# A change to a kernel

A Trainium2 kernel in raw Bass. Each change is traced through the code before it is run; then its result is given, and at the end why.

## The inputs

From the reference program:

~~~python
D_MODEL = 2048
BATCH = 1
SEQ = 256
DEPTH = 1
MEM_LEN = 256
MIX_W = D_MODEL
LRU_W = MIX_W // 4
LRU_BLOCKS = 4
LRU_CONV = 4
LRU_C = 8.0
ML_W = 3 * MIX_W // 8
ML_HEADS = 4
ML_DH = ML_W // ML_HEADS
ML_QKV_BLOCK = 4
ML_CONV = 4
ML_CHUNK = 128
MO_W = MIX_W - LRU_W - ML_W
MO_HEADS = 6
MO_DH = MO_W // MO_HEADS
MOBA_BLOCK = 256
MOBA_TOPK = 3
MOBA_Q_CHUNK = 16
XA_HEADS = 4
XA_DH = 128
XA_W = XA_HEADS * XA_DH
RMS_EPS = 1e-6
LN_EPS = 1e-5
NEG_INF = -1e30
SPLIT_SIZES = (LRU_W, LRU_W, ML_W, ML_W, ML_W, ML_HEADS, ML_HEADS, MO_W, MO_W, MO_W, MO_W)
IN_COLS = sum(SPLIT_SIZES)
SPLIT_POINTS = tuple(int(v) for v in np.cumsum(SPLIT_SIZES)[:-1])
DEPTH_2 = 2
GRID_W = 64
CTX_LEN = 256
N_MIXERS = 2
N_POOL_LAYERS = (DEPTH_2 + N_MIXERS - 1) // N_MIXERS
N_MLA_LAYERS = DEPTH_2 // N_MIXERS
POOL_WIDTH = D_MODEL
POOL_GROUPS = 4
POOL_GROUP_DIM = POOL_WIDTH // POOL_GROUPS
POOL_WINDOWS = (2, 4, 8, 16)
MLA_HEADS = 16
Q_LORA_RANK = 512
KV_LORA_RANK = 512
Q_BLOCK = 128
def setup_inputs(seed=0):
    out = dict(first_inputs(seed))
    for name, value in second_inputs(seed + 1).items():
        if name != "x":
            out[name + "_2"] = value
    return out
def setup_inputs(seed=0):
    import zlib
    import numpy as np
    out = dict(_drawn_inputs(seed))
    spreads = {}
    factors = {'mix_norm_g': 2.87,
     'lru_ba': 8.0,
     'lru_bx': 8.0,
     'ml_conv_b': 5.031,
     'ml_bi': 64.0,
     'ml_norm_g': 7.864,
     'xa_norm_g': 8.0,
     'mem_norm_g': 8.0,
     'ada_b_2': 3.274,
     'pool_b_grp_2': 8.0,
     'mla_q_norm_2': 3.429}
    for name, (base, spread) in spreads.items():
        noise = np.random.default_rng([zlib.crc32(name.encode()), seed]).standard_normal(out[name].shape)
        drawn = base * np.exp(spread * noise) if base else spread * noise
        out[name] = jnp.asarray(drawn.astype(out[name].dtype))
    for name, factor in factors.items():
        out[name] = (out[name] * factor).astype(out[name].dtype)
    return out
~~~

## The kernel

This version passes the check below. Parts that the changes do not touch are left out, as marked.

~~~python
from contextlib import ExitStack
import numpy as np
import concourse.bass as bass
from concourse import mybir
F32 = mybir.dt.float32
F32R = mybir.dt.float32r
ACT = mybir.ActivationFunctionType
ALU = mybir.AluOpType
AX = mybir.AxisListType
P = 128
T = 256
D = 2048
KD = D // P
GW = 512
# ... lines 15 to 40 left out
def plan(steps):
# ... lines 42 to 45 left out
    for p in steps:
        p.chunk0, p.tile0 = chunk, tile
        p.freed = "act" if p.kind in ("copy1", "copy2", "grp", "gain1", "gain2") else "dve"
        p.free0 = count[p.freed]
# ... lines 50 to 87 left out
    of = {
        "mem_g": a["mem_norm_g"][0], "mix_g": a["mix_norm_g"][0], "c": a["c_2"][0], "c_ctx": a["c_ctx_2"],
        "lru_conv_w": a["lru_conv_w"][0], "xa_g": a["xa_norm_g"][0], "final_g": a["final_norm_g"],
        "pre0": a["pre_norm_2"][0], "ada_b0": a["ada_b_2"][0], "ada_b1": a["ada_b_2"][1], "pre1": a["pre_norm_2"][1],
        "post0": a["post_norm_2"][0], "post1": a["post_norm_2"][1], "pool_b": a["pool_b_grp_2"][0],
        "pool_s": a["pool_scale_2"][0], "ml_conv_w": a["ml_conv_w"][0], "ml_conv_b": a["ml_conv_b"][0],
# ... lines 94 to 103 left out
LX, LZ, U, O, Z, G = 40, 44, 48, 54, 60, 66
# ... lines 105 to 116 left out
    def inc(self, ins, *key):
        self.done += 1
        assert self.order[key] == self.done, (key, self.order[key], self.done)
        ins.then_inc(self.sem, 1)
        if self.chain:
            self.chain.wait_ge(self.sem, self.done)
    def wait(self, eng, *key):
        eng.wait_ge(self.sem, self.order[key])
def build(nc, a, out):
# ... lines 126 to 131 left out
    win_b = Product("win_b", w_in, 4, 1, 3, 1, "root1", dest=LX + 24, col0=6 * GW)
    win_c = Product("win_c", w_in, 4, 6, 4, 1, "root1", dest=MIXED, col0=3336, banks=4)
    mixa = Product("mixa", w_out, 2, 4, 4, 1, "add1", half=1, dest=0, korder=[0, 1], banks=2)
    mixo = Product("mixo", w_out, 2, 4, 4, 1, "add1", half=1, dest=0, korder=[2, 3], banks=2)
    xq = Product("xq", wq, 4, 1, 4, 1, "root1", dest=40, banks=5)
    xo = Product("xo", wo, 1, 4, 4, 1, "add1", src="ps", dest=0, banks=6)
# ... lines 138 to 153 left out
    mo = Product("mo", mw_out, 4, 4, 2, 1, "token", width=GW, banks=4)
    pool_chain = [pu[3], pu[2], pg[3], pu[1], pg[2], pu[0], pg[1], pgate[3], pg[0], pgate[2], pgate[1], pgate[0], po]
    products = [kv, win_a, win_b, win_c, mixa, mixo, xq, xo] + pool_chain + [cq, mg01, mg2, ckv, kr, mg3]
    for j in range(8):
        products += [uq[j], ukv[j]]
    products += [mo]
# ... lines 160 to 163 left out
    SPARSE = {win_c: {divmod(c, 4): 2 for c in range(1, 24, 2)},
              mixa: {key: 2 for key in ((0, 0), (0, 1), (1, 1), (2, 0), (2, 1), (3, 1))},
              mixo: {(i, 1): 2 for i in range(4)},
              xq: {(0, 1): 2, (0, 3): 2}, xo: {(1, 0): 2, (3, 0): 2}}
# ... lines 168 to 179 left out
    with ctx:
# ... lines 181 to 189 left out
        BIG = sb("big", [P, NB, T])
# ... lines 191 to 208 left out
        ident = sb("ident", [P, P])
# ... lines 210 to 216 left out
        PB = [ctx.enter_context(nc.psum_tensor(f"bank{i}", [P, 512], F32)) for i in range(8)]
        raw_ready = [[sem(f"raw_ready{n}{h}") for h in range(2)] for n in range(2)]
        hi_ready, lo_ready, chunk_done, tile_done = sem("hi_ready"), sem("lo_ready"), sem("chunk_done"), sem("tile_done")
        dve_freed, act_freed = sem("bank_freed_dve"), sem("bank_freed_act")
# ... lines 221 to 226 left out
        freed = {"dve": dve_freed, "act": act_freed}
        ident_in, blocks_in, mask_in, vec_in = [sem(n + "_in") for n in ("ident", "blockmask", "mlmask", "vectors")]
# ... lines 229 to 278 left out
        def act_high(act, p, i, j):
            c = p.chunk0 + p.chunks * i + j
            slot = c % 2
            for h in range(2):
# ... lines 283 to 286 left out
                for view in packed(p):
                    ins = nc.scalar.activation(view(HI[:, slot, ks, :], False), view(RAW[:, slot, ks, :], True), ACT.Copy)
# ... lines 289 to 324 left out
        def act_evac(act, p, i, only=None):
            for n in range(p.tiles) if only is None else [only]:
                if p.kind == "copy1":
                    wait_tile(act, p, i, n)
                    nc.scalar.activation(dest_ap(p, i, n), PB[p.bank[i, n]][:, 0:T], ACT.Copy).then_inc(act_freed, 1)
                elif p.kind == "copy2":
# ... lines 331 to 338 left out
                    nc.scalar.activation(d, src, ACT.Copy).then_inc(act_freed, 1)
# ... lines 340 to 346 left out
                elif p.kind == "gain2":
# ... lines 348 to 351 left out
                    for q in range(2):
                        nc.scalar.activation(d[:, q * T:(q + 1) * T], bank[:, q * T:(q + 1) * T], ACT.Copy,
# ... lines 354 to 367 left out
        def dve_evac(dve, p, i, only=None):
            for n in range(p.tiles) if only is None else [only]:
                d = dest_ap(p, i, n)
                if p.kind == "sum1":
                    wait_tile(dve, p, i, n)
                    both = PB[p.bank[i, n]][:, :].rearrange("p (s t) -> p t s", s=2)
                    nc.vector.tensor_reduce(d, both, AX.X, ALU.add).then_inc(dve_freed, 1)
                if p.kind == "gate1":
                    dve.wait_ge(gate_ready, p.gate0 + p.tiles * i + n + 1)
                    nc.vector.tensor_tensor(d, d, PB[p.bank[i, n]][:, 0:T], ALU.mult).then_inc(dve_freed, 1)
                elif p.kind == "add1":
                    wait_tile(dve, p, i, n | 1 if p.banks == 2 else n)
                    nc.vector.tensor_tensor(d, own_half(p, PB[p.bank[i, n]], n), d, ALU.add).then_inc(dve_freed, 1)
                elif p.kind == "root1":
                    wait_tile(dve, p, i, n)
                    nc.vector.tensor_tensor(d, PB[p.bank[i, n]][:, 0:T], RM if p is kv else RST[:, :], ALU.mult).then_inc(dve_freed, 1)
                elif p.kind == "latent1":
# ... lines 385 to 387 left out
                    nc.vector.tensor_tensor(d, bank[:, 0:T], RX, ALU.mult).then_inc(dve_freed, 1)
                elif p.kind == "gate2":
                    dve.wait_ge(gate_ready, p.gate0 + n + 1)
                    nc.vector.tensor_tensor(GT(p, n), GT(p, n), PB[p.bank[i, n]][:, :], ALU.mult).then_inc(dve_freed, 1)
                    dve.wait_ge(dve_freed, p.free0 + n + 1)
# ... lines 393 to 416 left out
        def dve_strip_columns(dve):
# ... lines 418 to 423 left out
            nc.vector.tensor_tensor(SUM4[:, :], ident[:, 0:24], ident[:, 32:56], ALU.add).then_inc(strip_columns, 1)
            for n in range(2):
                dve.wait_ge(strip_columns, 4 + n)
                nc.vector.tensor_tensor(SUM4[:, :], SUM4[:, :], ident[:, 64 + 32 * n:88 + 32 * n], ALU.add).then_inc(strip_columns, 1)
# ... lines 428 to 460 left out
        def act_rows(act, turn):
# ... lines 462 to 465 left out
            nc.scalar.activation(ROWS[turn][0:rows_, :], PB[4][0:rows_, :], ACT.Copy).then_inc(rows_moved, 1)
# ... lines 467 to 591 left out
        PRIMED = {"front": [win_c], "cross": [xo]}
# ... lines 593 to 595 left out
        def prime(eng, name, split):
            for p in PRIMED.get(name, []):
                split(eng, p, 0, 0)
# ... lines 599 to 638 left out
        def row_diagonal(diag, sums, h):
            return nc.vector.tensor_scalar(diag[:, h * P:(h + 1) * P], ident[:, :], sums[:, h:h + 1], None, ALU.mult)
# ... lines 641 to 647 left out
        def act_norm_high(act, n, first=0, last=None):
            for k in range(first, n["nk"] if last is None else last):
                act.wait_ge(hf_ready, n["hf0"] + k + 1)
                if n["shift"] is None:
                    nc.scalar.activation(n["dst"](k, 0), hf_tile(n, k), ACT.Copy).then_inc(xh_ready, 1)
# ... lines 653 to 712 left out
        def pe_front(pe):
# ... lines 714 to 736 left out
            pe_product(pe, win_b)
        def act_front(act):
            s = nc.scalar.activation
            act.dma_start(PV[:, :], a["vectors"]).then_inc(vec_in, 16)
            act.dma_start(ident[:, :], a["ident"]).then_inc(ident_in, 16)
# ... lines 742 to 746 left out
            def channels_high(half, t0, gain, q, loaded, name):
                act.wait_ge(loaded[q], 16)
                for k in range(4):
                    ins = s(operand_of(half, q, 0)[:, k, :], tile(t0 + 4 * q + k), ACT.Copy,
# ... lines 751 to 791 left out
            act_product(act, win_b, last=False)
            act_high(act, win_c, 0, 0)
        def dve_front(dve):
# ... lines 795 to 853 left out
            dve_product(dve, win_b, former=win_a)
            dve_low(dve, win_c, 0, 0)
            dve_evac(dve, win_b, 0)
            dve_strip_columns(dve)
        def sp_front(sp):
# ... lines 859 to 872 left out
            sp_product(sp, win_b)
# ... lines 874 to 912 left out
        lru_tap = steps("lru_tap_act", [("c3", b) for b in range(4)])
# ... lines 914 to 989 left out
        order = [("ml", 6), ("lru", 4), ("mo", 6), ("xo", 4), ("pp3", 4), ("pp2", 4), ("pp1", 4), ("pp0", 4), ("py3", 4), ("py2", 4), ("py1", 4), ("py0", 4)]
# ... lines 991 to 994 left out
        def act_split(act, name, k, src, dst):
            nc.scalar.activation(dst, src, ACT.Copy).then_inc(split_hi, 1)
# ... lines 997 to 1010 left out
        fg_in, sel_in, lw_in = sem("forget_rows_in"), sem("sel_in"), sem("lru_w_in")
# ... lines 1012 to 1067 left out
        def pe_mgates(pe):
# ... lines 1069 to 1071 left out
            for q in range(6):
                ins = pe.transpose(PB[7][:, 4 * q:4 * q + 4], QR(q), ident[0:4, 0:4])
# ... lines 1074 to 1099 left out
        def act_projected(act, i):
            s = nc.scalar.activation
            mp_pe.wait(act, "q", i)
            mp_act.inc(s(QTT(i), PB[5][:, 0:T], ACT.Copy), "q", i)
            mp_pe.wait(act, "k", i)
            mp_act.inc(s(tile(KT + i), PB[6][:, 0:T], ACT.Copy, scale=DH ** -0.5), "k", i)
            mp_act.inc(s(KTV[:, i * P:(i + 1) * P], PB[6][:, T:T + P], ACT.Copy, scale=DH ** -0.5), "kt", i)
            mp_pe.wait(act, "v", i)
            mp_act.inc(s(VTV[:, :, i * P:(i + 1) * P], PB[7][:, 0:T].rearrange("p (c f) -> p c f", c=2), ACT.Copy), "v", i)
# ... lines 1109 to 1113 left out
        def act_gate_copy(act, i):
            og_pe.wait(act, "o", i | 1)
            og_so.inc(nc.scalar.activation(SOV[:, :, i * P:(i + 1) * P], gate_bank(i).rearrange("p (c f) -> p c f", c=2),
                                           ACT.Copy), "so", i)
# ... lines 1118 to 1130 left out
        def pe_out_gate(pe, i):
# ... lines 1132 to 1134 left out
            for c in range(2):
                ins = pe.transpose(gate_bank(i)[:, c * P:(c + 1) * P], tile(O + i)[:, c * P:(c + 1) * P], ident[:, :])
# ... lines 1137 to 1212 left out
        def act_states(act, h):
            mh_pe.wait(act, "cs", h)
            for n, (t, r0, r1, off) in enumerate(segs(h)):
                ins = nc.scalar.activation(CS[r0:r1, t, :], PB[CS_BANK[h]][r0:r1, 256 * n:256 * n + 193], ACT.Copy)
# ... lines 1217 to 1253 left out
            v, st = nc.vector, mh_norm
            h, c = units[u]
            hn = HNV[:, c, DH * h:DH * (h + 1)]
            mh_act.wait(dve, "std", u)
            st.inc(v.reciprocal(MV_(u)[:, 1:2], MV_(u)[:, 1:2]), "rs", u)
            st.wait(dve, "rs", u)
            st.inc(v.tensor_scalar(hn, hn, MV_(u)[:, 0:1], MV_(u)[:, 1:2], ALU.subtract, ALU.mult), "hn", u)
        mf_act = steps("mf_act", [("z", i) for i in range(6)])
        mf_dve = steps("mf_dve", [("z", i) for i in range(6)] + [("y", i) for i in range(6)])
        mf_pe = steps("mf_pe", [("t", i) for i in range(6)])
        def finish_bank(i):
            return PB[5 + i // 2][:, (i % 2) * T:(i % 2 + 1) * T]
        def dve_finish(dve, i):
            mf_pe.wait(dve, "t", i | 1)
            mf_dve.inc(nc.vector.scalar_tensor_tensor(tile(Z + i), finish_bank(i), V["ml_g"][:, i:i + 1], tile(Z + i),
                                                      ALU.mult, ALU.mult), "y", i)
        def pe_finish(pe, i):
            mh_norm.wait(pe, "hn", 7)
            for c in range(2):
                ins = pe.transpose(finish_bank(i)[:, c * P:(c + 1) * P], HNV[:, c, i * P:(i + 1) * P], ident[:, :])
            mf_pe.inc(ins, "t", i)
        def pe_beside(pe, c):
            if c == 1:
                pe.wait_ge(lw_in, 32)
                pe_lru(pe, 0)
                pe_lru(pe, 1)
            elif c == 2:
                pe_lru(pe, 2)
                pe_lru(pe, 3)
                pe_out_gate(pe, 0)
                pe_out_gate(pe, 1)
            elif c == 3:
                for i in range(2, 6):
                    pe_out_gate(pe, i)
            elif 5 <= c <= 10:
                pe_project(pe, c - 5)
            elif c == 11:
                pe_mgates(pe)
            elif c == 12:
                for h in range(3):
                    pe_states(pe, h)
            elif c == 13:
                pe_states(pe, 3)
                pe_scores(pe, 0)
                pe_scores(pe, 1)
            elif 14 <= c <= 17:
                u = 2 * (c - 14)
                pe_values(pe, u)
                pe_values(pe, u + 1)
                if u < 6:
                    pe_scores(pe, u + 2)
                    pe_scores(pe, u + 3)
            elif c == 19:
                for i in range(6):
                    pe_finish(pe, i)
# ... lines 1309 to 1314 stand in the diff
                lru_act.inc(s(sp4, V["lru_lambda"], ACT.Abs), "abs")
                lru_act.inc(s(sp4, sp4, ACT.Exp, scale=-1.0), "exp")
                for i in range(3):
                    act_out_gate(act, i)
                act_ml_tap(act, 0)
            elif c == 1:
                for i in range(1, 6):
                    act_ml_tap(act, i)
                act_high(act, win_c, 0, 2)
                for i in range(3, 6):
                    act_out_gate(act, i)
                mg_dve.wait(act, "f")
                mg_act.inc(s(rY, rF, ACT.Abs), "abs")
                mg_act.inc(s(rY, rY, ACT.Exp, scale=-1.0), "exp")
            elif c in (2, 3):
                act_lru_gates(act, 2 * c - 4)
                act_lru_gates(act, 2 * c - 3)
            elif c == 4:
                for i in range(6):
                    act_gate_copy(act, i)
                for i in range(5):
                    act_silu(act, i)
            elif c == 5:
                act_silu(act, 5)
            elif 6 <= c <= 11:
                act_projected(act, c - 6)
                if c == 8:
                    for i in range(6):
                        mf_act.inc(s(tile(O + i), tile(Z + i), ACT.Sigmoid), "z", i)
                if c == 10:
                    act_rates(act)
                if c == 11:
                    act_lru_decay(act)
            elif c == 13:
                for h in range(4):
                    act_weights(act, h)
                for h in range(3):
                    act_states(act, h)
            elif c == 14:
                act_states(act, 3)
            elif c == 15:
                for b in range(4):
                    lru_dve.wait(act, "q2", b)
                    lru_act.inc(s(lq(b), lq(b), ACT.Sqrt), "sq", b)
            elif 16 <= c <= 19:
                act_spread(act, 2 * c - 32)
                if c == 18:
                    act_high(act, win_c, 4, 3)
                act_spread(act, 2 * c - 31)
            elif c == 22:
                lru_dve.wait(act, "y", 3)
                for i in range(6):
                    mf_dve.wait(act, "y", i)
                    act_split(act, "ml", i, tile(Z + i), XS[:, 4 + i, 0, T:2 * T])
                act.dma_start(DIST, a["dist"].rearrange("(q p) k -> p q k", p=P)).then_inc(dist_in, 16)
# ... lines 1370 to 1465 left out
        def act_middle(act):
# ... lines 1467 to 1476 left out
            act_high(act, mixo, 0, 0)
            act_moba(act, 8)
        def dve_middle(dve):
# ... lines 1480 to 1496 left out
            dve_low(dve, mixo, 0, 0)
# ... lines 1498 to 1525 left out
        def pe_cross_values(pe, n):
            if n:
                cr_act.wait(pe, "v", n - 1)
            for m in range(4):
                ins = pe.transpose(PB[7][:, m * P:(m + 1) * P], cr_v(2 * n + m // 2)[:, (m % 2) * P:(m % 2 + 1) * P], ident[:, :])
            cr_pe.inc(ins, "v", n)
        def act_cross_values(act, n):
            cr_pe.wait(act, "v", n)
            cr_act.inc(nc.scalar.activation(cr_two(n), PB[7][:, :], ACT.Copy), "v", n)
        def pe_cross(pe):
            def turn(h):
                cr_dve.wait(pe, "nr", h, 1)
                if h >= 2:
                    cr_act.wait(pe, "pt", h - 2)
                for kt in range(2):
                    for qt in range(2):
                        ins = pe.transpose(cr_turned(h)[:, kt * T + qt * P:kt * T + (qt + 1) * P],
                                           CL(h)[:, qt, kt * P:(kt + 1) * P], ident[:, :])
                cr_pe.inc(ins, "t", h)
            def output(h):
                cr_act.wait(pe, "pt", h)
                if h >= 2:
                    pe.wait_ge(split_lo, splits["xo"] + h - 1)
                for kt in range(2):
                    ins = pe.matmul(cr_out(h)[:, 0:T], cr_v(h)[:, kt * P:(kt + 1) * P], CP(h)[:, kt, :],
                                    start=kt == 0, stop=kt == 1)
                cr_pe.inc(ins, "o", h)
            for h in range(HEADS):
                pe.wait_ge(dve_freed, xq.free0 + h + 1)
                for qt in range(2):
                    ins = pe.matmul(cr_scores(h)[:, qt * T:(qt + 1) * T], cr_q(h)[:, qt * P:(qt + 1) * P], cr_k(h),
                                    start=True, stop=True, skip_group_check=True)
                cr_pe.inc(ins, "s", h)
            cr_act.wait(pe, "v", 1)
            turn(0)
            for h in range(HEADS):
                if h + 1 < HEADS:
                    turn(h + 1)
                output(h)
        def act_cross(act):
            s = nc.scalar.activation
            def exponentials(h):
                m = cr_stat(h)
                cr_dve.wait(act, "nm", h)
                if h >= 2:
                    cr_pe.wait(act, "t", h - 2)
                for qt in range(2):
                    cr_act.inc(s(CL(h)[:, qt, :], cr_scores(h)[:, qt * T:(qt + 1) * T], ACT.Exp, bias=m[:, qt:qt + 1], scale=scale_o,
                                 accum_out=m[:, 2 + qt:3 + qt]), "e", h, qt)
            def turned(h):
                cr_pe.wait(act, "t", h)
                if h >= 2:
                    cr_pe.wait(act, "o", h - 2)
                cr_act.inc(s(CP(h).rearrange("p a t -> p (a t)"), cr_turned(h)[:, :], ACT.Copy), "pt", h)
            def high(h):
                cr_pe.wait(act, "o", h)
                act_split(act, "xo", h, cr_out(h)[:, 0:T], cr_operand(h, 0))
            s(small[:, 63:64], EPS, ACT.Exp).then_inc(exp_table, 1)
            prime(act, "cross", act_high)
            exponentials(0)
            exponentials(1)
# ... lines 1587 to 1594 stand in the diff
            high(2)
            high(3)
        def dve_cross(dve):
            v, st = nc.vector, cr_dve
            def maxima(h):
                m = cr_stat(h)
                cr_pe.wait(dve, "s", h)
                st.inc(v.tensor_reduce(m[:, 0:2], cr_scores(h)[:, :].rearrange("p (q t) -> p q t", q=2), AX.X, ALU.max), "mx", h)
                st.inc(v.tensor_scalar(m[:, 0:2], m[:, 0:2], -scale_o, None, ALU.mult), "nm", h)
            def probs(h):
                m = cr_stat(h)
                cr_act.wait(dve, "e", h, 1)
                st.inc(v.reciprocal(m[:, 2:4], m[:, 2:4]), "rs", h)
                for qt in range(2):
                    st.inc(v.tensor_scalar(CL(h)[:, qt, :], CL(h)[:, qt, :], m[:, 2 + qt:3 + qt], None, ALU.mult), "nr", h, qt)
            def low(h):
# ... lines 1611 to 1625 stand in the diff
        mb_zz = steps("moba_z_dve", [("z", h) for h in range(6)])
        mb_pe = steps("moba_pe", [("v", 0), ("v", 1), ("s", 0), ("v", 2), ("s", 1), ("t", 0), ("s", 2), ("t", 1), ("o", 0),
                                  ("s", 3), ("t", 2), ("o", 1), ("s", 4), ("t", 3), ("o", 2), ("s", 5), ("t", 4), ("o", 3),
                                  ("t", 5), ("o", 4), ("o", 5)])
        mb_act = steps("moba_act", [("v", 0), ("v", 1), ("e", 0, 0), ("e", 0, 1), ("v", 2), ("pt", 0)]
                       + [x for h in range(1, 6) for x in (("e", h, 0), ("e", h, 1), ("pt", h))])
        mb_dve = steps("moba_dve", [x for h in range(6) for x in
                                    [("l", h), ("mx", h), ("nm", h)] + ([("o", h - 2)] if h >= 2 else [])
                                    + [("rs", h), ("nr", h, 0), ("nr", h, 1)]] + [("o", 4), ("o", 5)])
        ML = lambda h: BIG[:, 40 + 2 * (h % 2):42 + 2 * (h % 2), :]
        MP = lambda h: BIG[:, 44 + 2 * (h % 2):46 + 2 * (h % 2), :]
        mb_stat = lambda h: AST[:, 4 * (h % 2):4 * (h % 2) + 4]
        mo_operand = lambda h, part: XS[:, 10 + h, part, T:2 * T]
        def pe_moba(pe, c):
            def turn_values(n):
                if n == 2:
                    mb_act.wait(pe, "v", 1)
                for m in range(4):
                    ins = pe.transpose(PB[(6, 7, 7)[n]][:, m * P:(m + 1) * P],
                                       tile(MV[2 * n + m // 2])[:, (m % 2) * P:(m % 2 + 1) * P], ident[:, :])
                mb_pe.inc(ins, "v", n)
            def scores(h):
                if h:
                    mb_dve.wait(pe, "l", h - 1)
                for qt in range(2):
                    ins = pe.matmul(PB[5][:, qt * T:(qt + 1) * T], tile(MQ[h])[:, qt * P:(qt + 1) * P], tile(MK[h]),
                                    start=True, stop=True)
                mb_pe.inc(ins, "s", h)
            def turn_probs(h):
                mb_dve.wait(pe, "nr", h, 1)
                if h:
                    mb_act.wait(pe, "pt", h - 1)
                else:
                    mb_act.wait(pe, "v", 0)
                for kt in range(2):
                    for qt in range(2):
                        ins = pe.transpose(PB[6][:, kt * T + qt * P:kt * T + (qt + 1) * P],
                                           ML(h)[:, qt, kt * P:(kt + 1) * P], ident[:, :])
                mb_pe.inc(ins, "t", h)
            def output(h):
                mb_act.wait(pe, "pt", h)
                if h:
                    mb_dve.wait(pe, "o", h - 1)
                else:
                    mb_act.wait(pe, "v", 2)
                for kt in range(2):
                    ins = pe.matmul(PB[7][:, 0:T], tile(MV[h])[:, kt * P:(kt + 1) * P], MP(h)[:, kt, :],
                                    start=kt == 0, stop=kt == 1)
                mb_pe.inc(ins, "o", h)
            if c == 0:
                pe.wait_ge(dve_freed, win_c.free0 + 24)
                mf_dve.wait(pe, "y", 5)
                turn_values(0)
                turn_values(1)
                scores(0)
# ... lines 1681 to 1693 left out
        def act_moba(act, c):
            s = nc.scalar.activation
            def values(n):
                mb_pe.wait(act, "v", n)
                mb_act.inc(s(BIG[:, MV[2 * n]:MV[2 * n] + 2, :].rearrange("p a t -> p (a t)"), PB[(6, 7, 7)[n]][:, :], ACT.Copy),
                           "v", n)
            def exponentials(h):
                mb_dve.wait(act, "nm", h)
                if h >= 2:
                    mb_pe.wait(act, "t", h - 2)
                for qt in range(2):
                    mb_act.inc(s(ML(h)[:, qt, :], ML(h)[:, qt, :], ACT.Exp, bias=mb_stat(h)[:, qt:qt + 1], scale=scale_o,
                                 accum_out=mb_stat(h)[:, 2 + qt:3 + qt]), "e", h, qt)
            def probs(h):
                mb_pe.wait(act, "t", h)
                if h >= 2:
                    mb_pe.wait(act, "o", h - 2)
                mb_act.inc(s(MP(h).rearrange("p a t -> p (a t)"), PB[6][:, :], ACT.Copy), "pt", h)
            if c == 0:
                act.wait_ge(dve_freed, win_c.free0 + 24)
                for h in range(6):
                    mb_z.inc(s(tile(O + h), tile(MZ[h]), ACT.Sigmoid), "z", h)
            elif c == 1:
                values(0)
                values(1)
                exponentials(0)
            elif c == 2:
                values(2)
                probs(0)
                exponentials(1)
            elif c < 7:
                probs(c - 2)
                exponentials(c - 1)
            elif c == 7:
                probs(5)
                for h in range(4):
                    mb_dve.wait(act, "o", h)
                    act_split(act, "mo", h, tile(MZ[h]), mo_operand(h, 0))
            else:
                for h in (4, 5):
                    mb_dve.wait(act, "o", h)
                    act_split(act, "mo", h, tile(MZ[h]), mo_operand(h, 0))
        def dve_moba(dve, c):
# ... lines 1737 to 1745 left out
            def probs(h):
                mb_act.wait(dve, "e", h, 1)
                st.inc(v.reciprocal(mb_stat(h)[:, 2:4], mb_stat(h)[:, 2:4]), "rs", h)
                for qt in range(2):
                    st.inc(v.tensor_scalar(ML(h)[:, qt, :], ML(h)[:, qt, :], mb_stat(h)[:, 2 + qt:3 + qt], None, ALU.mult),
                           "nr", h, qt)
# ... lines 1752 to 1759 left out
            elif c < 7:
# ... lines 1761 to 1765 left out
                probs(c - 1)
            elif c == 7:
                output(4)
            else:
                for h in range(4):
                    dve_split(dve, "mo", h, tile(MZ[h]), mo_operand(h, 1), mo_operand(h, 0))
                output(5)
                for h in (4, 5):
                    dve_split(dve, "mo", h, tile(MZ[h]), mo_operand(h, 1), mo_operand(h, 0))
# ... lines 1775 to 1817 left out
        def pe_mixo(pe):
# ... lines 1819 to 1821 left out
            for c in range(8):
                i, j = divmod(c, 2)
                if c < 2:
                    pe.wait_ge(split_lo, splits["mo"] + (2, 6)[c])
                pe_chunk(pe, mixo, i, j, slab_after(mixo, i, j))
# ... lines 1827 to 1840 left out
        def act_mixo(act):
            s = nc.scalar.activation
            def operand(i):
                for n in range(4):
                    k = 4 * i + n
                    act.wait_ge(dve_freed, mixo.free0 + k + 1)
                    mix_act.inc(s(XS[:, k, 0, 0:T], tile(k), ACT.Copy, scale=V["xa_g"][:, k:k + 1]), "h", k)
# ... lines 1848 to 1850 left out
            act.wait_ge(split_lo, splits["mo"] + 6)
# ... lines 1852 to 1855 left out
            for c in range(8):
                i, j = divmod(c, 2)
                if c:
                    act_high(act, mixo, i, j)
# ... lines 1860 to 1868 left out
            for j in range(4):
# ... lines 1870 to 1872 left out
                if j == 1:
                    act.wait_ge(chunk_done, 2 * (mixo.chunk0 + 8))
# ... lines 1875 to 1883 left out
        def dve_mixo(dve):
# ... lines 1885 to 1893 left out
            for c in range(8):
                i, j = divmod(c, 2)
                if c:
                    dve_low(dve, mixo, i, j)
                if i and j == 0:
                    dve_evac(dve, mixo, i - 1)
                if i and j == 1:
                    operand(i - 1)
                dve_ada(dve, mixo, i, j)
            for j in range(4):
                dve_low(dve, xq, 0, j)
                if j == 0:
# ... lines 1906 to 1910 left out
                    dve_evac(dve, mixo, 3)
# ... lines 1912 to 1930 left out
        def pe_xo(pe):
# ... lines 1932 to 1934 left out
            pe.wait_ge(split_lo, splits["xo"] + 4)
            for i in range(4):
                pe_chunk(pe, xo, i, 0, slab_after(xo, i, 0))
# ... lines 1938 to 1951 left out
        def act_xo(act):
            def squares(i):
                for n in range(4):
                    k = 4 * i + n
                    act.wait_ge(dve_freed, xo.free0 + k + 1)
# ... lines 1957 to 1960 left out
            for i in range(4):
                if unprimed(xo, i, 0):
                    act_high(act, xo, i, 0)
# ... lines 1964 to 1975 left out
        def dve_xo(dve):
# ... lines 1977 to 1979 left out
            for i in range(4):
                if unprimed(xo, i, 0):
                    dve_low(dve, xo, i, 0)
                if i == 1:
                    dve_operand(dve, norms["pre0c"], 12, 16)
                if i:
                    dve_evac(dve, xo, i - 1)
                    fold(i - 1)
                dve_ada(dve, xo, i, 0)
            dve_low(dve, pu[3], 0, 0)
            dve_evac(dve, xo, 3)
# ... lines 1991 to 2016 left out
        def dve_pool(dve, g, n):
            v, st = nc.vector, pool_dve
            w, left = 2 ** (g + 1), 2 ** g
            dve.wait_ge(act_freed, pu[g].free0 + n + 1)
# ... lines 2021 to 2253 left out
        def act_po_latents(act):
            po_dve.wait(act, "s", 11)
            for n in range(4):
                k, d = 12 + n, dest_ap(po, 3, n)
                po_pe.wait(act, "x", n // 2)
                nc.scalar.activation(d[:, 0:T], po_region(0, n), ACT.Copy, scale=MODS[:, 4, k:k + 1])
                po_act.inc(nc.scalar.activation(tile(72 + n), po_region(0, n), ACT.Square), "x", n)
        def act_po_context(act, n):
            k, d = 12 + n, dest_ap(po, 3, n)
            wait_tile(act, po, 3, n | 1)
            nc.scalar.activation(d[:, T:2 * T], po_region(1, n), ACT.Copy, scale=MODS[:, 5, k:k + 1])
# ... lines 2265 to 2269 left out
        def dve_po_context_sums(dve):
            for n in range(4):
                dve.wait_ge(act_freed, po.free0 + 12 + n + 1)
# ... lines 2273 to 2275 left out
        def act_shift_columns(act, k0, k1):
# ... lines 2277 to 2279 left out
            nc.scalar.activation(out_, shift, ACT.Copy).then_inc(shift_high, 1)
# ... lines 2281 to 2284 left out
        def act_raw_operand(act, g):
            post_dve.wait(act, "x", g)
            for k in range(4 * (3 - g), 4 * (3 - g) + 4):
                nc.scalar.activation(XS[:, k, 0, 0:T], tile(k), ACT.Copy, scale=MODS[:, 0, k:k + 1]).then_inc(raw_high, 1)
# ... lines 2289 to 2294 left out
        def dve_po_sum(dve, k):
            if k == 0:
                return
            dve.wait_ge(act_freed, po.free0 + k + 1)
# ... lines 2299 to 2309 left out
        def act_latents(act):
# ... lines 2311 to 2356 left out
            for j in range(4):
# ... lines 2358 to 2366 left out
                if j == 1:
                    act.wait_ge(dve_freed, cq.free0 + 4)
# ... lines 2369 to 2374 left out
            for j in range(4):
# ... lines 2376 to 2378 left out
                if j == 1:
                    act.wait_ge(act_freed, ckv.free0 + 4)
# ... lines 2381 to 2477 left out
        def pe_latents(pe):
# ... lines 2479 to 2530 left out
            for j in range(4):
                pe_chunk(pe, mg3, 0, j)
                if j == 1:
                    post_act.wait(pe, "rkv")
                    pe.wait_ge(rope_in, 48)
                    pe.wait_ge(act_freed, kr.free0 + 1)
# ... lines 2537 to 2572 left out
        before = lambda j, u, n: divmod(4 * j + u - n, 4)
        def pe_pairs(pe):
# ... lines 2575 to 2586 left out
            def probs(a, u):
                la_dve.wait(pe, "nr", a, u)
                if u:
                    la_act.wait(pe, "pt", a, u - 1)
                else:
                    la_act.wait(pe, "v", a, 1)
                for kt in range(4):
                    ins = pe.transpose(PB[7][:, kt * P:(kt + 1) * P], PP[u % 2][:, kt * P:(kt + 1) * P], ident[:, :])
                la_pe.inc(ins, "t", a, u)
# ... lines 2596 to 2604 left out
            for j in range(10):
# ... lines 2606 to 2618 left out
                if att:
                    pe.wait_ge(act_freed, uq[a].free0 + 3)
                    pe.wait_ge(act_freed, ukv[a].free0 + 4)
# ... lines 2622 to 2624 left out
                    for h in range(2):
                        if a:
                            la_act.wait(pe, *(("e", a - 1, 3), ("pt", a - 1, 3))[h])
                        for kt in range(4):
                            ins = pe.transpose(PB[6 + h][:, kt * P:(kt + 1) * P], v_of(a, h)[:, kt * P:(kt + 1) * P], ident[:, :])
# ... lines 2630 to 2641 left out
                if att:
                    probs(a, 0)
                product(ukv, 1)
                if att:
                    output(a, 0)
                    scores(a, 2)
                    probs(a, 1)
                product(ukv, 2)
                beside_last(2)
                if att:
                    output(a, 1)
                    scores(a, 3)
                    probs(a, 2)
                product(ukv, 3)
                if att:
                    output(a, 2)
                    probs(a, 3)
        def act_pairs(act):
            s = nc.scalar.activation
            def exponentials(a, u):
                m = AST[:, 2 * (u % 2):2 * (u % 2) + 2]
                la_dve.wait(act, "nm", a, u)
                b, w = before(a, u, 2)
                if b >= 0:
                    la_pe.wait(act, "t", b, w)
                la_act.inc(s(PP[u % 2], PB[5 + u % 2][:, :], ACT.Exp, bias=m[:, 0:1], scale=mla_scale, accum_out=m[:, 1:2]),
                           "e", a, u)
            def transposed(a, u):
# ... lines 2670 to 2673 left out
                la_act.inc(s(PPT[u % 2], PB[7][:, :], ACT.Copy), "pt", a, u)
            act_high(act, ukv[0], 0, 0)
            for j in range(10):
                a = j - 1
                att = 0 <= a < 8
                if j == 9:
                    act_high(act, mo, 1, 0)
                if j >= 2:
                    la_dve.wait(act, "o", j - 2, 3)
                    la_act.inc(s(XS[:, 2 * j - 4:2 * j - 2, 0, 0:T], OT, ACT.Copy), "hi", j - 2)
                if att:
                    for h in range(2):
# ... lines 2686 to 2688 left out
                        la_act.inc(s(VA[h].rearrange("p k d -> p (k d)"), PB[6 + h][:, :], ACT.Copy), "v", a, h)
# ... lines 2690 to 2692 left out
                if att:
                    exponentials(a, 0)
                if j < 8:
                    act_evac(act, uq[j], 0, 2)
                    act_high(act, uq[j + 1] if j < 7 else mo, 0, 0)
                if j == 8:
                    act_high(act, mo, 0, 2)
                if att:
                    exponentials(a, 1)
# ... lines 2702 to 2705 left out
                if att:
                    exponentials(a, 2)
# ... lines 2708 to 2710 left out
                if j == 8:
                    act_high(act, mo, 0, 3)
                if att:
                    exponentials(a, 3)
# ... lines 2715 to 2721 left out
                if j == 7:
                    act_high(act, mo, 0, 1)
        def dve_pairs(dve):
# ... lines 2725 to 2730 left out
            def probs(a, u):
                m = AST[:, 2 * (u % 2):2 * (u % 2) + 2]
                la_act.wait(dve, "e", a, u)
                st.inc(v.reciprocal(m[:, 1:2], m[:, 1:2]), "rs", a, u)
                st.inc(v.tensor_scalar(PP[u % 2], PP[u % 2], m[:, 1:2], None, ALU.mult), "nr", a, u)
# ... lines 2736 to 2741 left out
            for j in range(10):
# ... lines 2743 to 2749 left out
                if j == 9:
                    dve_low(dve, mo, 1, 0)
# ... lines 2752 to 2763 left out
                if j == 8:
                    dve_low(dve, mo, 0, 1)
                if on:
                    dve_evac(dve, uq[j], 0, 2)
                if att:
                    probs(a, 0)
                if j < 8:
                    dve_low(dve, uq[j + 1] if j < 7 else mo, 0, 0)
                if j == 8:
                    dve_low(dve, mo, 0, 2)
# ... lines 2774 to 2780 left out
                if att:
                    probs(a, 1)
# ... lines 2783 to 2786 left out
                if j == 8:
                    dve_low(dve, mo, 0, 3)
                if att:
                    probs(a, 2)
# ... lines 2791 to 2794 left out
                if att:
                    probs(a, 3)
# ... lines 2797 to 2799 left out
        def sp_pairs(sp):
            sp_chunk(sp, uq[0], 0, 0)
            sp_chunk(sp, ukv[0], 0, 0)
            for j in range(8):
                sp_chunk(sp, uq[j + 1] if j < 7 else mo, 0, 0)
                sp_unit(sp, UNITS[uq[j].name, 0, 0][0])
                if j < 7:
                    sp_chunk(sp, ukv[j + 1], 0, 0)
                else:
                    sp_chunk(sp, mo, 0, 1)
                sp_unit(sp, UNITS[uq[j].name, 0, 0][1])
                sp_unit(sp, UNITS[ukv[j].name, 0, 0][0])
                sp_unit(sp, UNITS[ukv[j].name, 0, 0][1])
        out_ready = sem("out_ready")
        XT = BIG[:, 16:32, :].rearrange("p (a k) t -> p a (k t)", a=2)
        YT = BIG[:, 48:64, :].rearrange("p (a k) t -> p a (k t)", a=2)
        piece = lambda n: (n // 2, n % 2, slice(GW * (n // 2), GW * (n // 2 + 1)))
        UNUSED = wide(67)
        SQS = small[:, 4:12].rearrange("p (i h) -> p h i", h=2)
        RT, SPARK = small[:, 0:2], small[:, 2:3]
        xt_pe = steps("x_turned_pe", [("t", n) for n in range(8)])
        xt_act = steps("x_turned_act", [("c", n) for n in range(8)])
        end_act = steps("end_act", [("q", i, h) for i in range(3) for h in range(2)] + [("spark",)]
                        + [(x, *y) for h in range(2) for x, y in (("q", (3, h)), ("r", (h,)))])
        end_dve = steps("end_dve", [(x, h) for h in range(2) for x in ("s", "r")])
        def pe_tokens(pe, i, j):
            c = mo.chunk0 + 4 * i + j
            slot, end = c % 2, (i, j) == (3, 3)
            def part(h, n):
                if j == 0 and h == 0:
                    pe_bank(pe, mo, i, n)
                    if (i, n) == (1, 1):
                        gate_dve.wait(pe, "b", 3)
                bank = PB[mo.bank[i, n]][:, :]
                for k in (2 * h, 2 * h + 1):
                    x = XS[:, KC * j + k, :, n * P:(n + 1) * P]
                    pe.matmul(bank, x[:, 0, :], HI[:, slot, k, :], start=j == 0 and k == 0, stop=False, skip_group_check=True)
                    pe.matmul(bank, x[:, 0, :], LO[:, slot, k, :], start=False, stop=False, skip_group_check=True)
                    ins = pe.matmul(bank, x[:, 1, :], HI[:, slot, k, :], start=False, stop=j == 3 and k == 3,
                                    skip_group_check=True)
                return ins
            if end:
                for n in range(2):
                    for h in range(2):
                        pe.wait_ge(lo_ready, 2 * c + h + 1)
                        ins = part(h, n)
                    if n:
                        ins.then_inc(chunk_done, 2)
                    else:
                        ins.then_inc(tile_done, 1)
                return
            for h in range(2):
                pe.wait_ge(lo_ready, 2 * c + h + 1)
                ins = part(h, 0)
                if h == 1 and j == 3:
                    ins.then_inc(tile_done, 1)
# ... lines 2856 to 2865 stand in the diff
            end_act.inc(nc.scalar.activation(UNUSED, PB[mo.bank[i, h]][:, :], ACT.Square, accum_out=SQS[:, h, i:i + 1]), "q", i, h)
        def act_mo(act):
            s = nc.scalar.activation
            for i in range(4):
                for j in range(4):
                    c = 4 * i + j
                    if c >= 5:
                        act_high(act, mo, i, j)
                    if j == 0 and i:
                        for h in range(2):
                            act_squares(act, i - 1, h)
# ... lines 2877 to 2883 stand in the diff
                end_dve.wait(act, "s", h)
                end_act.inc(s(RT[:, h:h + 1], RT[:, h:h + 1], ACT.Sqrt, bias=EPS, scale=1.0 / D), "r", h)
        def dve_by_gates(dve, i, h):
            end_act.wait(dve, "q", i, h)
            cols = slice(GW * i, GW * (i + 1))
            nc.vector.tensor_tensor(halves(YT[:, h, cols]), halves(PB[mo.bank[i, h]][:, :]), GATE[i], ALU.mult).then_inc(dve_freed, 1)
        def dve_mo(dve):
            v = nc.vector
            for i in range(4):
                for j in range(4):
                    if 4 * i + j >= 5:
                        dve_low(dve, mo, i, j)
                    if j == 0 and i:
                        for h in range(2):
                            dve_by_gates(dve, i - 1, h)
            for h in range(2):
                end_act.wait(dve, "q", 3, h)
                end_dve.inc(v.tensor_reduce(RT[:, h:h + 1], SQS[:, h, :], AX.X, ALU.add), "s", h)
                dve_by_gates(dve, 3, h)
                end_act.wait(dve, "r", h)
                end_dve.inc(v.reciprocal(RT[:, h:h + 1], RT[:, h:h + 1]), "r", h)
                dve.wait_ge(dve_freed, mo.free0 + 7 + h)
                for i in range(4):
                    cols = slice(GW * i, GW * (i + 1))
                    xt_act.wait(dve, "c", 2 * i + h)
                    v.scalar_tensor_tensor(XT[:, h, cols], YT[:, h, cols], RT[:, h:h + 1], XT[:, h, cols],
                                           ALU.mult, ALU.add).then_inc(out_ready, 1)
        def pe_mo(pe):
            la_act.wait(pe, "hi", 7)
            la_dve.wait(pe, "lo", 7)
            for c in range(3, 16):
                pe_tokens(pe, *divmod(c, 4))
                if 4 <= c <= 11:
                    pe_turn_x(pe, c - 4)
        def sp_out(sp):
            for n in range(8):
                h, cols = n // 4, slice(GW * (n % 4), GW * (n % 4 + 1))
                sp.wait_ge(out_ready, n + 1)
                sp.dma_start(out[0, h * P:(h + 1) * P, cols], XT[:, h, cols]).then_inc(out_done, 16)
            sp.wait_ge(out_done, 16 * 8)
        STAGES = ["front", "middle", "mixo", "cross", "xo", "latents",
                  "pairs", "mo"]
# ... lines 2926 to 2932 stand in the diff
            sp_front(sp)
            sp_product(sp, win_c)
            for p in [mixa, mixo, xq, xo] + pool_chain + [cq, mg01, mg2, ckv, kr, mg3]:
                sp_product(sp, p)
            sp_pairs(sp)
            for c in range(2, 16):
                sp_chunk(sp, mo, *divmod(c, 4))
            sp_out(sp)
        @block.gpsimd
        def _(pool):
            pool.dma_start(gb[0:4, 0:1], a["ml_bi"].rearrange("l h -> h l")).then_inc(gb_in, 16)
            pool.dma_start(gb[0:4, 1:2], a["ml_bf"].rearrange("l h -> h l")).then_inc(gb_in, 16)
            pool_gate_rows(pool)
        @block.scalar
        def _(act):
            for name, st in all_steps:
                if name.endswith("_act"):
                    st.chain = act
            stages_ = dict(front=act_front, middle=act_middle, mixo=act_mixo,
                           cross=act_cross, xo=act_xo, latents=act_latents, pairs=act_pairs, mo=act_mo)
            run(act, "act", stages_)
        @block.vector
        def _(dve):
            for name, st in all_steps:
                if name.endswith("_dve"):
                    st.chain = dve
            stages_ = dict(front=dve_front, middle=dve_middle,
                           mixo=dve_mixo, cross=dve_cross, xo=dve_xo, latents=dve_latents, pairs=dve_pairs,
                           mo=dve_mo)
            run(dve, "dve", stages_)
        @block.tensor
        def _(pe):
            stages_ = dict(front=pe_front, middle=pe_middle, mixo=pe_mixo,
                           cross=pe_cross, xo=pe_xo, latents=pe_latents, pairs=pe_pairs, mo=pe_mo)
            run(pe, "pe", stages_)
def constants():
    p = np.arange(P)
    t = np.arange(T)
    dist = t[None, :] - t[:, None]
    freqs = 10000.0 ** (-np.arange(16, dtype=np.float32) / np.float32(16))
    pos = np.stack([t // 64, t % 64]).astype(np.float32)
    axis, part, f = (p % 64) // 32, (p % 32) // 16, p % 16
    ang = pos[axis, :] * freqs[f].astype(np.float32)[:, None]
    rot = np.zeros((P, P), np.float32)
    partner = np.where(part == 0, p + 16, p - 16)
    rot[partner, p] = np.where(part == 0, -1.0, 1.0)
    edges = []
    for w in (2, 4, 8, 16):
        left = w // 2
        counts = np.minimum(t + w - left, T) - np.maximum(t - left, 0)
        edges.append((w / counts)[np.r_[0:8, T - 8:T]])
    return {
        "ident": np.eye(P, dtype=np.float32),
        "blockmask": (p[:, None] // 4 == p[None, :] // 4).astype(np.float32),
        "mlmask": np.where(p[:, None] <= p[None, :], 0.0, NEG).astype(np.float32),
# ... lines 2988 to 3012 left out
~~~

## The check

Each version is built for the chip and then run in the instruction-level simulator with its race detector on. The run must end, and the outputs must be finite and agree with the reference within bounds. A version can fail by a data race, a semaphore race, a deadlock, NaN or inf, wrong values, a read of memory that it has not written, or a refusal by the build. The simulator fills memory that was never written with NaN and refuses most reads of bytes that still belong to an earlier tile.

## Change 1, to the kernel above

~~~diff
--- before.py
+++ after.py
@@ -1309,6 +1309,7 @@
         def act_beside(act, c):
             s = nc.scalar.activation
             if c == 0:
+                act.wait_ge(dve_freed, win_b.free0 + 3)
                 for b in range(4):
                     act_lru_tap(act, b)
                 act.dma_start(rF, BIG[4:8, G, :]).then_inc(fg_in, 16)
@@ -1587,8 +1588,8 @@
             turned(0)
             exponentials(2)
             turned(1)
+            exponentials(3)
             high(0)
-            exponentials(3)
             turned(2)
             high(1)
             turned(3)
@@ -1611,15 +1612,15 @@
                 dve_split(dve, "xo", h, cr_out(h)[:, 0:T], cr_operand(h, 1), cr_operand(h, 0))
             maxima(0)
             maxima(1)
-            prime(dve, "cross", dve_low)
             probs(0)
             maxima(2)
             probs(1)
             maxima(3)
+            probs(2)
             low(0)
-            probs(2)
+            probs(3)
+            prime(dve, "cross", dve_low)
             low(1)
-            probs(3)
             low(2)
             low(3)
         mb_z = steps("moba_z_act", [("z", h) for h in range(6)])
@@ -2856,10 +2857,10 @@
                 part(h, 1).then_inc(chunk_done, 1)
         def pe_turn_x(pe, n):
             k4, h, _ = piece(n)
-            if n:
-                xt_act.wait(pe, "c", n - 1)
+            if n >= 4:
+                xt_act.wait(pe, "c", n - 4)
             for m in range(4):
-                ins = pe.transpose(PB[4][:, m * P:(m + 1) * P], BIG[:, 4 * k4 + m, h * P:(h + 1) * P], ident[:, :])
+                ins = pe.transpose(PB[4 + n % 4][:, m * P:(m + 1) * P], BIG[:, 4 * k4 + m, h * P:(h + 1) * P], ident[:, :])
             xt_pe.inc(ins, "t", n)
         def act_squares(act, i, h):
             wait_tile(act, mo, i, h)
@@ -2877,7 +2878,7 @@
                     if 6 <= c <= 13:
                         n = c - 6
                         xt_pe.wait(act, "t", n)
-                        xt_act.inc(s(XT[:, n % 2, piece(n)[2]], PB[4][:, :], ACT.Copy), "c", n)
+                        xt_act.inc(s(XT[:, n % 2, piece(n)[2]], PB[4 + n % 4][:, :], ACT.Copy), "c", n)
             end_act.inc(s(SPARK, EPS, ACT.Sqrt), "spark")
             for h in range(2):
                 act_squares(act, 3, h)
@@ -2926,7 +2927,7 @@
         def run(eng, me, stage_fn):
             for name in STAGES:
                 stage_fn[name](eng)
-                if name not in ("middle", "mixo","cross", "xo", "latents", "pairs", "mo"):
+                if name not in ("front", "middle", "mixo","cross", "xo", "latents", "pairs", "mo"):
                     stage_end(eng, me)
         @block.sync
         def _(sp):
~~~

### Trace

1. The hunks in order:
- `act_beside`, c == 0: a new ACT wait on `dve_freed` for `win_b.free0 + 3`, ahead of the LRU taps.
- `act_cross`: `exponentials(3)` moves ahead of `high(0)`.
- `dve_cross`: `low(0)` goes after `probs(2)`; `prime(dve, "cross", dve_low)` goes after `probs(3)` and ahead of `low(1)`.
- `pe_turn_x`/`act_mo`: bank 4 becomes `PB[4 + n % 4]`, and the wait becomes `n >= 4` on `n - 4`.
- `run`: "front" joins the stages without `stage_end`, so no stage end remains on ACT, DVE or PE.

2. New wait count. `win_b` is "root1", so `p.freed` is "dve". It has one output group of 3 tiles at `LX + 24`, which is 64..66, and 66 is `G`. `dve_evac(dve, win_b, 0)` gives three increments, so `free0 + 3` is reached exactly when tile 66 is written. That covers `act.dma_start(rF, BIG[4:8, G, :])`. Can it block? DVE gets there after `dve_low(dve, win_c, 0, 0)`, whose partner `act_high(act, win_c, 0, 0)` stands earlier on ACT, in `act_front`. No cycle is visible.

3. Barrier removed, ACT side. What of the front is unfinished when ACT starts its taps? PE has done `win_b`, its last front product, since the evacuation reads it. DVE has only `dve_strip_columns` left, which reads `ident` and writes `SUM4`. The printed ACT code of c == 0 touches neither.

4. Barrier removed, DVE and PE. DVE's `dve_low` of `win_c` (0, 0) needs ACT's last front instruction, so DVE enters the middle behind ACT's front, and behind PE's front through the evacuation. PE's first `win_c` chunk needs `lo_ready` from that same `dve_low`. It can run beside the `win_b` evacuation and the strip columns. Its banks go through `pe_bank`, whose body is left out. `pe_lru` at c == 1 follows taps that now lie behind the evacuation. Readers of `SUM4` and their waits on `strip_columns` are left out, so nothing is concluded against them. SP never called `run`, so its order is unchanged.

5. Step lists in the cross stage. `inc` asserts the order of keys. ACT's sequence of `cr_act` keys stays e0, e1, pt0, e2, pt1, e3, pt2, pt3, because `high` counts only on `split_hi`. DVE's `cr_dve` keys keep mx/nm 0, 1, probs 0, mx/nm 2, probs 1, mx/nm 3, probs 2, probs 3; `low` counts on `split_lo`. Neither assertion moves.

6. Does the cross stage deadlock? PE runs turn 0, turn 1, output 0, turn 2, output 1, turn 3, output 2, output 3. `exponentials(3)` needs nm 3 and t 1; t 1 needs only nr 1. DVE's `probs(2)` needs e 2, which ACT issues before pt 1. `low(0)` needs `high(0)`, which needs o 0, which needs pt 0. `probs(3)` needs e 3, now ahead of `high(0)`. Output 2 waits for `low(0)` and output 3 for `low(1)`; `probs(3)` asks for neither output. The primed `dve_low` needs ACT's early `act_high` and weight slots left by chunks before the cross. Everything advances.

7. Data in the cross stage: could `exponentials(3)` overwrite something still read? If `CL(3)` shares `CL(1)`, t 1 closes it. If the statistics are shared by parity, nm 3 follows `probs(1)` on a chained DVE. An output bank reused by output 2 is guarded by `split_lo` of `splits["xo"] + 1`, which is `low(0)` wherever it sits.

8. Turns of x. n = 0: bank 4, no wait; n = 1, 2, 3: banks 5, 6, 7, no wait; n = 4: bank 4, waits for c 0; n = 7: bank 7, waits for c 3. ACT reads the same `4 + n % 4` after t n, so each reuse is closed. Are banks 5 to 7 free on first use? The pairs use `PB[5 + u % 2]`, `PB[6 + h]` and `PB[7]`; ACT's e(7, 3) and pt(7, 3) precede its "hi" 7, and `pe_mo` waits for that.

9. In the last stage, step "b" of the gate work must be over by `gate_dve.wait(pe, "b", 3)` in chunk 4, ahead of `pe_turn_x(pe, 0)`. `mo` has `banks=4`; the assignment is left out, but bank 4 lay outside it already, fitting banks 0..3. PE writing bank 5 while ACT reads bank 4 is allowed, as the Trainium skill's PSUM page puts collisions per bank and quadrant. Sources are tiles 0..15 and `XT` is 16..31, so no overlap arises. At n = 4 PE waits for c 0, which ACT issues at its c = 6, needing no later chunk than PE has issued.

10. Weighing: no fault is found in printed lines. The riskiest access is the middle starting without the front's barrier, chiefly ACT's read of tile `G`, closed by `act.wait_ge(dve_freed, win_b.free0 + 3)`. What remains is a possible race in unseen middle lines against the strip columns or `win_b` banks. The forecast is a pass.

Verdict before the run: it passes the check (chance of passing: 77 in 100).

### Result

The version passed the check. It also gave the right result on a Trainium2 chip.

## Why change 1 passed

A near version failed with a data race:

~~~text
RaceCondition: Single-core race (core 0)
READ(big) without proper synchronization with prior op WRITE(big) which is DVE instruction #252, but this READ is only synchronized with DVE instructions through #247. The current op is SDMA packets on HWDGE queue of Activation (qActDynamicHW) engines 0,1,2,3 (#11 on engine 0).
Prior Instruction I-4694 : DVE TensorTensor wait:S[chunk_done]>=72 out=[dt.float32@big_set+16896:[[19968, 128], [1, 256]]] in=[dt.float32@bank6_set:[[512, 128], [1, 256]], dt.float32@rstd_set:[[256, 128], [1, 256]]] op=AluOpType.mult  update:S[bank_freed_dve]++1
[cut]
~~~

From that version to this one:

~~~diff
--- before.py
+++ after.py
@@ -1310,4 +1310,5 @@
             s = nc.scalar.activation
             if c == 0:
+                act.wait_ge(dve_freed, win_b.free0 + 3)
                 for b in range(4):
                     act_lru_tap(act, b)
~~~

The weakest point is the start of the middle stage once "front" joins the stages that skip `stage_end`. ACT then issues `act.dma_start(rF, BIG[4:8, G, :])` with no stage boundary behind `win_b`'s evacuation. The line that keeps it right is `act.wait_ge(dve_freed, win_b.free0 + 3)`.

The numbers agree. `win_b` has `dest=LX + 24` = 64 and three tiles, 64 to 66, and `G` is 66. Each "root1" evacuation does `.then_inc(dve_freed, 1)`, so the third increment belongs to tile 66.

The near version lacks only this wait. Its message names a DVE TensorTensor with `mult` from bank6 and `rstd`, writing `big` at 16896 = 66 × 256 and incrementing `bank_freed_dve`: tile `G`'s evacuation, DVE #252. The reader sits on Activation's queue and is ordered only through #247. The message does not print its address, so the `rF` load is the likely reader.

In the kernel before the change, `run` called `stage_end` after "front". Its body is left out, but it is the printed candidate for what protected the read. The deciding rule comes from the message and the code; the DMA page adds that a DMA's semaphore wait happens on the issuing sequencer before dispatch.

The trace in hindsight. The forecast was right. Step 2 decided it, by tying `free0 + 3` to tile 66 and the `rF` load; step 10 named that same access as the riskiest.

None of the steps fails. Recounted: tiles 64..66; `cr_act` e and pt keys e0, e1, pt0, e2, pt1, e3, pt2, pt3; output 2 waits for `low(0)`, output 3 for `low(1)`; banks 4 to 7, with n = 4 waiting for c 0 and n = 7 for c 3.

Step 4 rested on left-out bodies (`dve_low`, `pe_bank`, readers of `SUM4`), step 7 on unseen sharing of `CL` and banks, step 9 on unseen bank assignment. The pass settles these for the simulator; the correct chip run shows no harm in that run.

To carry over. When a stage boundary is removed, look for a DMA early in the next stage that reads a tile another engine evacuates late in the previous one, and count that its new wait reaches the increment of that very tile.
